# A change to a kernel

A Trainium2 kernel in Tile. Each change is traced through the code before it is run; then its result is given, and at the end why.

## The inputs

From the reference program:

~~~python
D_MODEL = 2048
BATCH = 1
SEQ = 256
DEPTH = 2
CTX_LEN = 256
GRID_W = 64
Q_BLOCK = 128
ROPE_THETA = 10000.0
EPS = 1e-6
GQA_HEADS = 8
GQA_KV_HEADS = 2
GQA_GROUP = GQA_HEADS // GQA_KV_HEADS
GQA_HEAD_DIM = 128
GQA_WIDTH = GQA_HEADS * GQA_HEAD_DIM
MLA_HEADS = 8
MLA_NOPE_DIM = 128
MLA_ROPE_DIM = 64
MLA_QK_DIM = MLA_NOPE_DIM + MLA_ROPE_DIM
MLA_V_DIM = 128
MLA_Q_RANK = 512
MLA_KV_RANK = 512
MLA_WIDTH = MLA_HEADS * MLA_V_DIM
D_MIX = GQA_WIDTH + MLA_WIDTH
IN_SIZES = (GQA_WIDTH, GQA_KV_HEADS * GQA_HEAD_DIM, GQA_KV_HEADS * GQA_HEAD_DIM, GQA_WIDTH,
            MLA_Q_RANK, MLA_KV_RANK, MLA_ROPE_DIM, MLA_WIDTH)
D_IN = GQA_WIDTH + 2 * GQA_KV_HEADS * GQA_HEAD_DIM + GQA_WIDTH + MLA_Q_RANK + MLA_KV_RANK + MLA_ROPE_DIM + MLA_WIDTH
kernel_name = "hybrid_gqa_mla_prefix_dit"
_drawn_inputs = setup_inputs
def setup_inputs(seed: int = 0) -> dict:
    key = jax.random.key(seed)
    ks = jax.random.split(key, 16)
    f = jnp.float32
    nrm = lambda k, shape, s: jax.random.normal(k, shape, f) * s
    return {
        "x": nrm(ks[0], (BATCH, SEQ, D_MODEL), 1.0),
        "c": nrm(ks[1], (BATCH, D_MODEL), 1.0),
        "ctx": nrm(ks[2], (BATCH, CTX_LEN, D_MODEL), 1.0),
        "c_ctx": nrm(ks[3], (D_MODEL,), 1.0),
        "w_ada": nrm(ks[4], (DEPTH, D_MODEL, 3 * D_MODEL), 0.5 * D_MODEL ** -0.5),
        "b_ada": nrm(ks[5], (DEPTH, 3 * D_MODEL), 0.01),
        "norm_g": 1.0 + nrm(ks[6], (DEPTH, D_MODEL), 0.02),
        "w_in": nrm(ks[7], (DEPTH, D_MODEL, D_IN), D_MODEL ** -0.5),
        "q_gain": 1.0 + nrm(ks[8], (DEPTH, GQA_HEAD_DIM), 0.02),
        "k_gain": 1.0 + nrm(ks[9], (DEPTH, GQA_HEAD_DIM), 0.02),
        "cq_gain": 1.0 + nrm(ks[10], (DEPTH, MLA_Q_RANK), 0.02),
        "ckv_gain": 1.0 + nrm(ks[11], (DEPTH, MLA_KV_RANK), 0.02),
        "w_uq": nrm(ks[12], (DEPTH, MLA_Q_RANK, MLA_HEADS * MLA_QK_DIM), MLA_Q_RANK ** -0.5),
        "w_ukv": nrm(ks[13], (DEPTH, MLA_KV_RANK, MLA_HEADS * (MLA_NOPE_DIM + MLA_V_DIM)), MLA_KV_RANK ** -0.5),
        "w_out": nrm(ks[14], (DEPTH, D_MIX, D_MODEL), D_MIX ** -0.5),
        "final_g": 1.0 + nrm(ks[15], (D_MODEL,), 0.02),
    }
def setup_inputs(seed=0):
    import zlib
    import numpy as np
    out = dict(_drawn_inputs(seed))
    spreads = {}
    factors = {'ctx': 3.851,
     'b_ada': 8.0,
     'norm_g': 8.0,
     'q_gain': 8.0,
     'k_gain': 8.0,
     'cq_gain': 8.0,
     'ckv_gain': 8.0,
     'w_uq': 3.664,
     'final_g': 2.746}
    for name, (base, spread) in spreads.items():
        noise = np.random.default_rng([zlib.crc32(name.encode()), seed]).standard_normal(out[name].shape)
        drawn = base * np.exp(spread * noise) if base else spread * noise
        out[name] = __import__('jax').numpy.asarray(drawn.astype(out[name].dtype))
    for name, factor in factors.items():
        out[name] = (out[name] * factor).astype(out[name].dtype)
    return out
~~~

## The kernel

This version passes the check below. Parts that the changes do not touch are left out, as marked.

~~~python
from contextlib import ExitStack, nullcontext
from itertools import islice
import numpy as np
import concourse.bass as bass
import concourse.tile as tile
from concourse import mybir
F32 = mybir.dt.float32
F32R = mybir.dt.float32r
BF16 = mybir.dt.bfloat16
AF = mybir.ActivationFunctionType
ALU = mybir.AluOpType
AX = mybir.AxisListType
PSUM = bass.MemoryType.PSUM
DRAM = bass.MemoryType.DRAM
P = 128
D = 2048
KT = D // P
DEPTH = 2
EPS = 1e-6
LAT, CTX = (0, 1), (2, 3)
ALL = (0, 1, 2, 3)
C_KV, C_Q, C_GA, C_CQ, C_CKV, C_GM = 1024, 0, 1536, 2560, 3072, 3648
K_ID, K_SEL, K_MC, K_MS, K_N = 0, 128, 132, 260, 388
V_QG, V_KG, V_NG, V_BSH, V_BSC, V_BG, V_N = 0, 128, 256, 272, 288, 304, 320
NB_BLK, NB_RAW, NB_HI, NB_LO, NB_RAD = 14, 4, 3, 2, 2
NB_PT, NB_P, NB_TMP = 2, 3, 4
NB_ACC, NB_ATT = 4, 4
MV = 1
SH, SL = 1, 2
LC = 4
W2 = 0
BG4 = 0.0
FP = "11101110"
POOL_LO = 4
NG = 2
BG0, BG1, BG2 = 1.1, 0.9, 0.3
BGS = 4.1
BG3 = 0.5
TCKW = {"schedule_with_timeline_sim": True}
def fr(ap):
    return ap.bitcast(F32)
class Net:
    def __init__(self, ctx, tc, a):
        self.tc, self.nc, self.a = tc, tc.nc, a
        ep = lambda name, **kw: ctx.enter_context(tc.tile_pool(name=name, **kw))
        self.cp = ep("cp", bufs=1)
        self.bp = ep("bp", bufs=NB_BLK)
        self.wp = ep("wp", bufs=NB_HI)
        self.tp = ep("tp", bufs=2)
        self.sp = ep("sp", bufs=24)
        self.ps = ep("ps", bufs=1, space=PSUM)
        self.dp = ep("dp", bufs=1, space=DRAM)
        self.n = 0
        self.bg = []
        self.sums, self.ada_l1 = {}, False
        self.bg_rate = 0.0
        self.bg_due = 0.0
        self.nlo = self.nw = 0
        self.start = True
        self.ra = self.order = None
        self.fast = False
    def nm(self, s):
        self.n += 1
        return f"{s}_{self.n}"
    def blk(self, s, dt=F32):
        return self.bp.tile([P, 2048], dt, tag="blk", name=self.nm(s))
    def tmp(self, s="tmp"):
        return self.tp.tile([P, 512], F32, tag="tmp", name=self.nm(s), bufs=NB_TMP)
    def sm(self, *shape):
        n = int(np.prod(shape))
        t = self.sp.tile([P, 16], F32, tag="sm", name=self.nm("sm"))[:, :n]
        if len(shape) == 2:
            t = t.rearrange("p (a b) -> p a b", a=shape[0])
        return t
    def bank(self, tag):
        bufs = {"acc": NB_ACC, "att": NB_ATT}[tag]
        return self.ps.tile([P, 512], F32, tag=tag, name=self.nm(tag), bufs=bufs)
    def raw(self, src, k, w, tag="raw"):
        t = self.wp.tile([P, 1024], F32, tag=tag, name=self.nm(tag), bufs=NB_RAW if tag == "raw" else NB_RAD)
        v = t[:, : k * w].rearrange("p (k n) -> p k n", k=k)
        after = self.ra if self.start else self.last if tag == "rad" else None
        with self.tc.issue_after(after.ins) if after else nullcontext():
            i = self.nc.sync.dma_start(out=v, in_=src.rearrange("(k p) n -> p k n", p=P))
        if tag == "raw":
            self.last = i
        return t, v
    def behind(self, on=True):
        return self.tc.issue_after(self.last.ins) if on else nullcontext()
    def wtile(self, src, k, w):
        nc = self.nc
        self.nw += 1
        t = self.raw(src, k, w, "rad" if self.start and self.nw % 3 == 0 else "raw")[0][:, : k * w]
        h = self.wp.tile([P, 1024], F32R, tag="hi", name=self.nm("hi"))[:, : k * w]
        lo = self.wp.tile([P, 1024], F32R, tag="lo", name=self.nm("lo"), bufs=NB_LO)[:, : k * w]
        self.nlo += 1
        e = nc.gpsimd if POOL_LO and self.nlo % POOL_LO == 0 else nc.vector
        n = k * w
        for z in range(SH):
            c = slice(z * n // SH, (z + 1) * n // SH)
            nc.scalar.copy(h[:, c], t[:, c])
        for z in range(SL):
            c = slice(z * n // SL, (z + 1) * n // SL)
            e.tensor_tensor(out=lo[:, c], in0=t[:, c], in1=fr(h[:, c]), op=ALU.subtract)
        self.bg_due += self.bg_rate
        while self.bg and self.bg_due >= 1.0:
            self.bg_due -= 1.0
            self.bg_step()
        if not self.bg:
            self.bg_due = 0.0
        v = lambda z: z.rearrange("p (k n) -> p k n", k=k)
        return v(h), v(lo)
    def bg_step(self):
        while self.bg:
            try:
                next(self.bg[0])
                return
            except StopIteration:
                self.bg.pop(0)
    def bg_flush(self, n=0):
        while len(self.bg) > n:
            self.bg_step()
    def mm3(self, out, lhs, rhs, first, last):
        (ah, al), (bh, bl) = lhs, rhs
        mm = self.nc.tensor.matmul
        mm(out, lhsT=ah, rhs=bh, start=first, stop=False)
        mm(out, lhsT=al, rhs=bh, start=False, stop=False)
        return mm(out, lhsT=ah, rhs=bl, start=False, stop=last)
    def split(self, hi, lo, src):
        self.nc.scalar.copy(hi, src)
        self.nc.vector.tensor_tensor(out=lo, in0=src, in1=fr(hi), op=ALU.subtract)
    def rsqrt(self, out, ss, n, d):
        shape = list(ss.shape)
        t = self.sm(*shape[1:])
        self.nc.gpsimd.tensor_scalar(out=t, in0=ss, scalar1=d / n, scalar2=EPS * d, op0=ALU.mult, op1=ALU.add)
        h = self.nhalf[:, : int(np.prod(shape[1:]))]
        if len(shape) == 3:
            h = h.rearrange("p (a b) -> p a b", a=shape[1])
        self.nc.gpsimd.tensor_tensor(out=out, in0=t, in1=h, op=ALU.pow)
    def setup(self):
        nc, a = self.nc, self.a
        cv = self.cp.tile([P, KT, 2], F32, name="cv")
        nc.sync.dma_start(out=cv, in_=a["cv"])
        self.nhalf = self.cp.tile([P, 16], F32, name="nhalf")
        nc.gpsimd.memset(self.nhalf, -0.5)
        self.ones = self.cp.tile([P, P], F32, name="ones")
        nc.gpsimd.memset(self.ones, 1.0)
        self.scp = self.cp.tile([P, KT, 34], F32, name="scp")
        nc.gpsimd.memset(self.scp, 0.0)
        nc.scalar.activation(self.scp[:, :, 2:4], cv, AF.Silu)
    def constants(self):
        nc, a = self.nc, self.a
        k = self.cp.tile([P, K_N], F32, name="k")
# ... lines 153 to 158 left out
        for l in range(DEPTH):
            self.vec.append(self.cp.tile([P, V_N], F32, name=f"vec{l}"))
            self.mod.append([self.cp.tile([P, KT, 2], F32, name=f"mod{l}{j}") for j in range(2)])
            self.gate_d.append(self.dp.tile([2, D], F32, name=f"gate_d{l}"))
        self.y_d = [self.dp.tile([P, 4, 512], F32, name=f"y_d{c}") for c in range(2)]
        self.xres = self.dp.tile([2 * P, D], F32, name="xres")
    def ada_store(self, l, kind, f, c0):
        nc = self.nc
        k0, n = c0 // P, f.shape[1]
        wide = lambda o: self.vec[l][:, o + k0 : o + k0 + n].unsqueeze(2).broadcast_to([P, n, 2])
        out = self.mod[l][kind][:, k0 : k0 + n, :]
        nc.vector.tensor_tensor(out=out, in0=f, in1=wide(V_BSC if kind else V_BSH), op=ALU.add)
        if kind:
            nc.vector.scalar_tensor_tensor(out=out, in0=out, scalar=1.0, in1=wide(V_NG), op0=ALU.add, op1=ALU.mult)
    def ada_pe(self, l, c0, w, ahead=False):
        nc = self.nc
        n = 2048 // w
        at = [(kind, m) for kind in (1, 0) for m in range(0, KT, n)]
        def load(kind, m):
            r = self.blk("ra").rearrange("p (k n) -> p k n", k=n)
            wa = self.a["w_ada0"][m * P : (m + n) * P, kind * D + c0 : kind * D + c0 + w]
            self.ra = nc.sync.dma_start(out=r, in_=wa.rearrange("(k p) n -> p k n", p=P))
            return r
        rs = {}
        if ahead:
            rs = {z: load(*z) for z in at}
            yield
        ps = self.bank("att")[:, :w]
        for kind, m in at:
            r = rs[kind, m] if ahead else load(kind, m)
            for i in range(n):
                g = i % 4
                o = 2 if kind else 0
                nc.tensor.matmul(
                    ps[32 * g : 32 * g + 32, :],
                    lhsT=self.scp[:, m + i, o : o + 32],
                    rhs=r[:, i, :],
                    start=kind == 1 and m + i < 4,
                    stop=kind == 0 and m + i >= 12,
                )
            if (kind, m) != at[-1]:
                yield
        part = self.tmp("part")[:, :w]
        nc.scalar.copy(part, ps)
        n = w // P
        f = self.bank("att")[:, : 4 * n].rearrange("p (k v) -> p k v", k=n)
        for i in range(n):
            nc.tensor.matmul(f[:, i, :], lhsT=part[:, i * P : (i + 1) * P], rhs=self.sel, start=True, stop=True)
        for kind in (1, 0):
            o = 0 if kind else 2
            self.ada_store(l, kind, f[:, :, o : o + 2], c0)
        yield
    def cb_tile(self):
        return self.tp.tile([P, 2, 1024], F32, tag="cb", name=self.nm("cb"), bufs=1)
    def ada_half(self, half, work):
        nc = self.nc
        cb = self.cb_tile()
        hs = slice(half * 1024, half * 1024 + 1024)
        with self.behind():
            nc.sync.dma_start(out=cb, in_=self.a["cr"][:, hs].partition_broadcast(P))
        nc.scalar.activation(cb, cb, AF.Silu)
        for l, kind, vs in work:
            if (l, kind) not in self.sums:
                self.sums[l, kind] = [self.cp.tile([P, KT, len(vs)], F32, name=self.nm("as"), tag=f"as{kind}{h}") for h in range(2)]
            out = self.sums[l, kind][half]
            r0 = (0 if l == 0 else D + kind * D)
            for k in range(KT):
                r = self.raw(self.a["w_adaT"][r0 + k * P : r0 + (k + 1) * P, hs], 1, 1024, "rad")[1][:, 0, :]
                for v in vs:
                    o = out[:, k, v : v + 1]
                    for i in range(NG):
                        cs = slice(i * 1024 // NG, (i + 1) * 1024 // NG)
                        junk = self.tp.tile([P, 1024 // NG], BF16, tag="junk", name=self.nm("junk"), bufs=1)
                        nc.vector.tensor_tensor_reduce(
                            out=junk, in0=r[:, cs], in1=cb[:, v, cs], scale=1.0, scalar=o if i else 0.0, op0=ALU.mult, op1=ALU.add, accum_out=o
                        )
                yield
    def ada_done(self, l, kind):
        nc = self.nc
        s0, s1 = self.sums[l, kind]
        nv = s0.shape[2]
        nc.vector.tensor_tensor(out=s0, in0=s0, in1=s1, op=ALU.add)
        if kind < 2:
            self.ada_store(l, kind, s0, 0)
            return
        g = self.tmp("g")[:, : nv * KT].rearrange("p (v k) -> p v k", v=nv)
        b = self.vec[l][:, V_BG : V_BG + KT].unsqueeze(1).broadcast_to([P, nv, KT])
        nc.vector.tensor_tensor(out=g, in0=s0.rearrange("p k v -> p v k"), in1=b, op=ALU.add)
        ps = self.bank("att")[: nv * KT, :P]
        nc.tensor.transpose(ps, g.rearrange("p v k -> p (v k)"), self.ident)
        o = self.tmp("gr")[: nv * KT, :P]
        nc.vector.tensor_copy(o, ps)
        nc.sync.dma_start(out=self.gate_d[l].rearrange("v (k p) -> (v k) p", p=P)[: nv * KT, :], in_=o)
    def ada_rest(self):
        b, m = (0, 1), [(1, 1, (0, 1)), (1, 0, (0, 1))]
        yield from self.ada_half(0, [(0, 2, b)])
        yield from self.ada_half(1, [(0, 2, b)])
        self.ada_done(0, 2)
        with self.behind():
            self.nc.sync.dma_start(out=self.vec[1], in_=self.a["vecs"][1])
        yield from self.ada_half(1, m)
        yield from self.ada_half(0, m)
        self.ada_done(1, 1)
        self.ada_done(1, 0)
        self.ada_l1 = True
        yield from self.ada_half(0, [(1, 2, (0,))])
        yield from self.ada_half(1, [(1, 2, (0,))])
        self.ada_done(1, 2)
    def ssq(self, x, out):
        for i in range(4):
            self.ssq1(x[:, i * 512 : (i + 1) * 512], out[:, i : i + 1])
    def ssq1(self, x, out):
        self.nc.scalar.activation(self.tmp("junk"), x, AF.Square, accum_out=out)
    def xnorm(self, x, ss4):
        nc = self.nc
        ss, r = self.sm(1), self.sm(1)
        nc.vector.tensor_reduce(out=ss, in_=ss4, axis=AX.X, op=ALU.add)
        self.rsqrt(r, ss, D, 1.0)
        nc.vector.tensor_scalar(out=x, in0=x, scalar1=r, scalar2=None, op0=ALU.mult)
    def stream(self):
        nc = self.nc
        fs = [self.v4t(self.blk("xT")) for _ in range(4)]
        b = self.bank("acc")
        for i in range(0, KT, 2):
            f = fs[i // 4][:, i % 4 : i % 4 + 2, :]
            nc.sync.dma_start(out=f, in_=self.a["xT"][i * P : (i + 2) * P, :].rearrange("(k p) t -> p k t", p=P))
            t = [self.tmp("sq") for _ in range(2)]
            for k in range(2):
                nc.scalar.activation(t[k], f[:, k, :], AF.Square)
            nc.vector.tensor_tensor(out=t[0], in0=t[0], in1=t[1], op=ALU.add)
            for j in ALL:
                nc.tensor.matmul(b[:, j : j + 1], lhsT=t[0][:, j * P : (j + 1) * P], rhs=self.ones[:, 0:1], start=i == 0 and j == 0, stop=i == KT - 2 and j == 3)
        ss, r = self.sm(4), self.sm(4)
        nc.vector.tensor_copy(ss, b[:, 0:4])
        self.rsqrt(r, ss, D, 1.0)
        wide = lambda z, a: z.unsqueeze(a).broadcast_to([P, 4, P])
        d = self.tmp("d")
        nc.vector.tensor_tensor(out=d.rearrange("p (t c) -> p t c", t=4), in0=wide(self.ident, 1), in1=wide(r, 2), op=ALU.mult)
        b = self.bank("acc")
        nc.tensor.matmul(b, lhsT=self.ones, rhs=d, start=True, stop=True)
        rb = self.cp.tile([P, 512], F32, name="rb")
        nc.scalar.copy(rb, b)
        return fs, rb
    def mod_T(self, k0, n, s, f, rb):
        nc = self.nc
        hi, lo = self.hT[k0 // 4]
        cs = slice(s * 256, s * 256 + 256)
        for k in range(k0, k0 + n):
            shift, scale = (self.mod[0][j][:, k, s : s + 1] for j in range(2))
            x, h, l = (z[:, k % 4, cs] for z in (f, hi, lo))
            nc.vector.scalar_tensor_tensor(out=x, in0=x, scalar=scale, in1=rb[:, cs], op0=ALU.mult, op1=ALU.mult)
            nc.scalar.activation(h, x, AF.Identity, bias=shift)
            nc.vector.scalar_tensor_tensor(out=l, in0=x, scalar=shift, in1=fr(h), op0=ALU.add, op1=ALU.subtract)
    def mod_part(self, l, k0, s, src, f):
        hi, lo = self.hT[k0 // 4]
        cs = slice(s * 256, s * 256 + 256)
        n = src.shape[1]
        for i in range(n):
            shift, scale = (self.mod[l][j][:, k0 + i, s : s + 1] for j in range(2))
            if i < MV:
                self.nc.vector.tensor_scalar(out=f[:, i, :], in0=src[:, i, :], scalar1=scale, scalar2=shift, op0=ALU.mult, op1=ALU.add)
            else:
                self.nc.scalar.activation(f[:, i, :], src[:, i, :], AF.Identity, bias=shift, scale=scale)
        j = k0 % 4
        self.split(hi[:, j : j + n, cs], lo[:, j : j + n, cs], f)
    def xT_pair(self, k0, xs):
        b = self.bank("att").rearrange("p (k t) -> p k t", k=2)
        for k in range(2):
            for t in range(2):
                self.nc.tensor.transpose(b[:, k, t * P : (t + 1) * P], xs[t][:, (k0 + k) * P : (k0 + k + 1) * P], self.ident)
        return b
    def norm_stream(self, l, s, xs):
        for k0 in range(0, KT, 2):
            b = self.xT_pair(k0, xs)
            self.mod_part(l, k0, s, b, self.tp.tile([P, 2, 256], F32, tag="p", name=self.nm("f"), bufs=NB_P))
    def h(self, kt, c):
        hi, lo = self.hT[kt // 4]
        return hi[:, kt % 4, c], lo[:, kt % 4, c]
    def proj_tok(self, l, c0, w, kts, ts, evac):
        wi = self.a["w_in"][l]
        banks = {}
        kts = list(kts)
        n = min(2, len(kts))
        for i in range(0, len(kts), n):
            k0 = kts[i]
            wh, wl = self.wtile(wi[k0 * P : (k0 + n) * P, c0 : c0 + w], n, w)
            for t in ts:
                if i == 0:
                    banks[t] = self.bank("acc")
                for k in range(n):
                    self.mm3(
                        banks[t][:, :w],
                        self.h(k0 + k, slice(t * P, t * P + P)),
                        (wh[:, k, :], wl[:, k, :]),
                        i == 0 and k == 0,
                        i == len(kts) - n and k == n - 1,
                    )
                if i == len(kts) - n:
                    evac(t, banks[t][:, :w])
    def proj_feat(self, l, c0, n, kts, out, mode, silu):
        nc = self.nc
        wi = self.a["w_in"][l]
        banks = [self.bank("acc") for _ in range(4)]
        kts = list(kts)
        m = min(2, len(kts))
        for k0 in kts[::m]:
            wh, wl = self.wtile(wi[k0 * P : (k0 + m) * P, c0 : c0 + 512], m, 512)
            for f in range(4):
                fs = slice(f * P, f * P + P)
                for k in range(m):
                    self.mm3(
                        banks[f][:, :n],
                        (wh[:, k, fs], wl[:, k, fs]),
                        self.h(k0 + k, slice(0, n)),
                        k0 == kts[0] and k == 0,
                        k0 == kts[-m] and k == m - 1,
                    )
                if k0 == kts[-m]:
                    self.evac_into(lambda f: out[:, f, :n], mode)(f, banks[f][:, :n])
        if silu:
            nc.scalar.activation(out[:, :, :n], out[:, :, :n], AF.Silu)
    def evac_into(self, dst, mode):
        nc = self.nc
        def f(t, ps):
            o = dst(t)
            if mode == "add":
                nc.vector.tensor_tensor(out=o, in0=ps, in1=o, op=ALU.add)
            elif t % 2:
                nc.scalar.copy(o, ps)
            else:
                nc.vector.tensor_copy(o, ps)
        return f
# ... lines 391 to 407 left out
    def tables(self, l):
# ... lines 409 to 412 left out
        for o in (V_QG, V_KG):
            g = self.vec[l][:, o : o + P]
            gc = self.cp.tile([P, 2, P], F32, name=self.nm("gc"), tag=f"gc{o}")
            gs = self.cp.tile([P, 2, P], F32, name=self.nm("gs"), tag=f"gs{o}")
# ... lines 417 to 426 left out
    def head_ss(self, x, heads, out, n, d):
        nc = self.nc
        t = self.tmp("sq")[:, : heads * P]
        ss = self.sm(heads)
        nc.scalar.activation(t, x, AF.Square)
        nc.vector.tensor_reduce(out=ss, in_=t.rearrange("p (h c) -> p h c", h=heads), axis=AX.X, op=ALU.add)
        self.rsqrt(out, ss, n, d)
    def gain_rope(self, x, heads, t, tab):
        gc, gs, g = tab
        if t in LAT:
            self.rope(x, heads, 64, gc[:, t, :], gs[:, t, :], x)
        else:
            v = x.rearrange("p (h c) -> p h c", h=heads)
            self.nc.gpsimd.tensor_tensor(out=v, in0=v, in1=g.unsqueeze(1).broadcast_to([P, heads, P]), op=ALU.mult)
    def transposed(self, x, n, hi, lo):
        b = self.bank("att")[:, : n * P].rearrange("p (n t) -> p n t", n=n)
        for i in range(n):
            self.nc.tensor.transpose(b[:, i, :], x[:, i * P : (i + 1) * P], self.ident)
        self.split(hi, lo, b)
    def post_q(self, acc, c, t, qT):
        x = acc[:, t, :]
        self.head_ss(x, 4, self.scq[:, t, 4 * c : 4 * c + 4], P, float(P))
        self.gain_rope(x, 4, t, self.tab[0])
        ts = slice(t * P, t * P + P)
        self.transposed(x, 4, qT[0][:, :, ts], qT[1][:, :, ts])
    def post_kv(self, acc, t):
        nc = self.nc
        x = acc[:, t, 0:256]
        r = self.sm(2)
        self.head_ss(x, 2, r, P, 1.0)
        v = x.rearrange("p (h c) -> p h c", h=2)
        nc.vector.tensor_tensor(out=v, in0=v, in1=r.unsqueeze(2).broadcast_to([P, 2, P]), op=ALU.mult)
        self.gain_rope(x, 2, t, self.tab[1])
        ts = slice(t * P, t * P + P)
        self.transposed(x, 2, self.kT[:, 0, :, ts], self.kT[:, 1, :, ts])
        self.split(self.v[:, 0, t, :], self.v[:, 1, t, :], acc[:, t, 256:512])
    def lat_ss(self, x, out, d):
        ss = self.sm(1)
        self.ssq1(x, ss)
        self.rsqrt(out, ss, 512, d)
    def post_cq(self, acc, t, cqT):
        x = acc[:, t, :]
        self.lat_ss(x, self.scm[:, t : t + 1], 192.0)
        self.nc.gpsimd.tensor_tensor(out=x, in0=x, in1=self.lg, op=ALU.mult)
        ts = slice(t * P, t * P + P)
        self.transposed(x, 4, cqT[0][:, :, ts], cqT[1][:, :, ts])
    def post_ckv(self, acc, kr, t, ckvT):
        nc = self.nc
        x = acc[:, t, :]
# ... lines 476 to 478 left out
        ts = slice(t * P, t * P + P)
# ... lines 480 to 489 left out
    def softmax(self, s, score, sc):
        nc = self.nc
        ks = slice(0, 512) if s == 0 else slice(256, 512)
        nk = ks.stop - ks.start
        l, nb = self.sm(2), self.sm(2)
        pr, banks = [], []
        for j in range(2):
            if s == 0 or j == 0:
                b = self.bank("att")
                t = self.tp.tile([P, 512], F32, tag="p", name=self.nm("p"), bufs=NB_P)
            c = slice(0, 512) if s == 0 else slice(j * nk, j * nk + nk)
            banks.append(b[:, c])
            pr.append(t[:, c])
            qs = slice((2 * s + j) * P, (2 * s + j + 1) * P)
            for i, (q, k) in enumerate(score):
                self.order = nc.tensor.matmul(banks[j], lhsT=q[:, qs], rhs=k[:, ks], start=i == 0, stop=i == len(score) - 1)
        groups = ((0,), (1,)) if s == 0 else ((0, 1),)
        for js in groups:
            c = slice(js[0], js[-1] + 1)
            v = banks[js[0]].unsqueeze(1) if s == 0 else b.rearrange("p (a k) -> p a k", a=2)
            nc.vector.tensor_reduce(out=nb[:, c], in_=v, axis=AX.X, op=ALU.max)
            nc.vector.scalar_tensor_tensor(out=nb[:, c], in0=nb[:, c], scalar=-1.0, in1=sc[:, c], op0=ALU.mult, op1=ALU.mult)
            for j in js:
                nc.scalar.activation(pr[j], banks[j], AF.Exp, bias=nb[:, j : j + 1], scale=sc[:, j : j + 1], accum_out=l[:, j : j + 1])
            nc.vector.reciprocal(l[:, c], l[:, c])
            for j in js:
                nc.gpsimd.tensor_scalar(out=pr[j], in0=pr[j], scalar1=l[:, j : j + 1], scalar2=1.0, op0=ALU.mult, op1=ALU.mult)
        return pr
    def mix(self, s, pr, vh, y):
        nc = self.nc
        kts = (0, 1, 2, 3) if s == 0 else (2, 3)
        pts = []
        for i in range(0, len(kts), 2):
            b = self.bank("att").rearrange("p (k t) -> p k t", k=2)
            for k in range(2):
                for j in range(2):
                    nc.tensor.transpose(b[:, k, j * P : (j + 1) * P], pr[j][:, (i + k) * P : (i + k + 1) * P], self.ident)
            pt = [self.tp.tile([P, 2, 256], F32R, tag=f"pt{z}", name=self.nm("pt"), bufs=NB_PT) for z in range(2)]
            self.split(pt[0], pt[1], b)
            pts += [(pt[0][:, k, :], pt[1][:, k, :]) for k in range(2)]
        o = self.bank("acc" if self.fill else "att")[:, :256]
        for i, kt in enumerate(kts):
            self.order = self.mm3(o, vh(kt), pts[i], i == 0, i == len(kts) - 1)
        yo = y[:, s * 256 : s * 256 + 256]
        nc.vector.tensor_tensor(out=yo, in0=o, in1=yo, op=ALU.mult)
    def attend(self, units, fill=None, prev=None, last=True):
        step = lambda: next(fill, None) if fill else None
        self.fill = fill and not last
        for i, u in enumerate(units + [None] * last):
            cur = (u, self.softmax(*u[:3])) if u else None
            if FP[2 * i % 8] == "1":
                step()
            if prev:
                (s, _, _, vh, y), pr = prev
                self.mix(s, pr, vh, y)
                if FP[(2 * i + 1) % 8] == "1":
                    step()
            prev = cur
        return prev
    @staticmethod
    def three(a, b):
        return [(a[0], b[0]), (a[1], b[0]), (a[0], b[1])]
    def gqa_heads(self, c, qT, g, streams):
        vh = lambda kt: (self.v[:, 0, kt, c * P : (c + 1) * P], self.v[:, 1, kt, c * P : (c + 1) * P])
        units = []
        for i in range(4):
            score = self.three([z[:, i, :] for z in qT], [self.kT[:, z, c, :] for z in range(2)])
            for s in streams:
                units.append((s, score, self.scq[:, 2 * s : 2 * s + 2, 4 * c + i], vh, g[:, i, :]))
        self.attend(units)
    def twice(self, parts, h0, n):
        x = self.tmp("tw")[:, : n * P]
        v = x.rearrange("p (h w c) -> p h w c", h=n, w=2)
        ins = [z[:, h0 * 64 : (h0 + n) * 64].rearrange("p (h c) -> p h c", h=n).unsqueeze(2).broadcast_to([P, n, 2, 64]) for z in parts]
        if len(ins) == 2:
            self.nc.gpsimd.tensor_tensor(out=v, in0=ins[0], in1=ins[1], op=ALU.add)
        else:
            self.nc.vector.tensor_copy(v, ins[0])
        return x
    def post_qr(self, t, ps):
        nc = self.nc
        parts = (ps,)
        if t in LAT:
            parts = self.rope(ps, 8, 32, self.cos_m[:, t, :], self.sin_m[:, t, :], None)
        ts = slice(t * P, t * P + P)
        for g in range(2):
            x = self.twice(parts, 4 * g, 4)
            b = self.bank("att").rearrange("p (h t) -> p h t", h=4)
            for i in range(4):
                nc.tensor.transpose(b[:, i, :], x[:, i * P : (i + 1) * P], self.ident)
            o = self.qrT[g][:, :, ts]
            nc.scalar.copy(o, b)
            nc.vector.tensor_tensor(out=o[64:128], in0=b[64:128], in1=fr(o[64:128]), op=ALU.subtract)
    def mla_qr(self, l, ts):
        wq = self.a["w_uq"][l]
        banks = {}
        for k0 in (0, 2):
            wh, wl = self.wtile(wq[k0 * P : (k0 + 2) * P, 1024:1536], 2, 512)
            for t in ts:
                if k0 == 0:
                    banks[t] = self.bank("acc")
                for k in range(2):
                    cs = slice(t * P, t * P + P)
                    self.mm3(
                        banks[t],
                        (self.cqT[0][:, k0 + k, cs], self.cqT[1][:, k0 + k, cs]),
                        (wh[:, k, :], wl[:, k, :]),
                        k0 == 0 and k == 0,
                        k0 == 2 and k == 1,
                    )
        for t in ts:
            self.post_qr(t, banks[t])
    def mla_pair(self, l, p, nq):
# ... lines 603 to 629 left out
        return (kn, vm, qn), steps()
    def after(self, i):
        return self.tc.issue_after(i.ins) if i else nullcontext()
    def mla_heads(self, p, kvq, g, streams, *fill):
        kn, vm, qn = kvq
        units = []
        for i in range(2):
            score = self.three([qn[:, z, i, :] for z in range(2)], [kn[:, z, i, :] for z in range(2)])
            qr = self.qrT[p // 2][:, 2 * (p % 2) + i, :]
            score += [(qr[0:64], self.krT[0:64, 0, :]), (qr, self.krT[:, 1, :])]
            vh = lambda kt, i=i: (vm[:, 0, kt, i * P : (i + 1) * P], vm[:, 1, kt, i * P : (i + 1) * P])
            for s in streams:
                units.append((s, score, self.scm[:, 2 * s : 2 * s + 2], vh, g[:, 2 * (p % 2) + i, :]))
        return self.attend(units, *fill)
    def split_y(self, g):
        hi, lo = self.pairT("y")
        for i in range(4):
            self.split(hi[:, i, :], lo[:, i, :], g[:, i, :])
        return hi, lo
    def split_y2(self, ga, gb):
        hi, lo = self.pairT("y")
        r = []
        for z, g in ((0, ga), (1, gb)):
            hl = [w.rearrange("p n t -> p (n t)")[:, z * 1024 : z * 1024 + 1024].rearrange("p (n t) -> p n t", n=4) for w in (hi, lo)]
            for i in range(4):
                self.split(hl[0][:, i, :], hl[1][:, i, :], g[:, i, :])
            r.append(hl)
        return r
    def out_proj(self, *args):
        for _ in self.out_steps(*args):
            pass
    def out_steps(self, l, c, heads, ys, ts, xs, done=None, apart=False):
        nc = self.nc
        wo = self.a["w_out"][l]
# ... lines 664 to 669 left out
        order = [(h0, t) for h0 in h0s for t in ts]
        if apart:
            order = [z for z in order if z[0] < h0s[-2]] + [(h0, t) for t in ts for h0 in h0s[-2:]]
        banks, w, last = {}, {}, None
# ... lines 674 to 702 left out
    def layer_common(self, l):
        nc = self.nc
        self.tab = self.tables(l)
        self.scq = self.cp.tile([P, 4, 8], F32, name=self.nm("scq"), tag="scq")
        self.scm = self.cp.tile([P, 4], F32, name=self.nm("scm"), tag="scm")
    def lat_gain(self, l, i):
        self.lg = self.tmp("lg")
        self.nc.sync.dma_start(out=self.lg, in_=self.a["lat_gain"][l][:, i, :])
    v4t = staticmethod(lambda z: z.rearrange("p (t c) -> p t c", t=4))
    def new_kv(self):
        kT = self.blk("kT", F32R)
        self.kT = kT.rearrange("p (z h t) -> p z h t", z=2, h=2)
        vv = self.blk("v", F32R)
        self.v = vv.rearrange("p (z t c) -> p z t c", z=2, t=4)
    def pairT(self, s, n=512, dt=F32R):
        if n == 256:
            v = self.blk(s, dt).rearrange("p (z n t) -> p z n t", z=2, n=4)
            return [v[:, 0], v[:, 1]]
        return [self.blk(s, F32R).rearrange("p (n t) -> p n t", n=4) for _ in range(2)]
    def new_krT(self):
        self.krT = self.cp.tile([P, 2, 512], F32R, name=self.nm("krT"), tag="krT")
    def layer0(self):
# ... lines 725 to 728 left out
        bgs = [[self.ada_pe(l, P * p[0], P * len(p), len(p) <= 1)] for p in parts]
        self.hT = [None] * 4
        self.constants()
        fs, rb = self.stream()
        next(bgs[0][0])
        nc.sync.dma_start(out=self.vec[0], in_=a["vecs"][0])
        self.bg += bgs[0]
        self.bg_flush()
        def modulated(p):
            for k0 in p[::2]:
                if k0 % 4 == 0:
                    self.hT[k0 // 4] = self.pairT("h")
                for s in (0, 1):
                    self.mod_T(k0, min(2, len(p)), s, fs[k0 // 4], rb)
        modulated(parts[0])
        acc = {}
        kr = self.cp.tile([P, 4, 64], F32, name="kr0", tag="kr")
        def run(name, kts, mode, post=None):
            if name not in acc:
                acc[name] = self.v4t(self.cb_tile().rearrange("p v k -> p (v k)") if name == "q0" else self.blk(name))
            dst = acc[name]
            whole = lambda t: dst[:, t, :]
            if name == "ckv":
                self.proj_tok(l, C_CKV, 288, kts, ALL, self.evac_into(lambda t: dst[:, t, 0:288], mode))
                e1 = self.evac_into(lambda t: dst[:, t, 288:512], mode)
                e2 = self.evac_into(lambda t: kr[:, t, :], mode)
                def ev(t, ps):
                    e1(t, ps[:, :224])
                    e2(t, ps[:, 224:288])
                    if post:
                        post(t)
                self.proj_tok(l, C_CKV + 288, 288, kts, ALL, ev)
            elif name == "g0":
                self.proj_feat(l, C_GA, 512, kts, dst, mode, KT - 1 in kts)
            else:
                c0 = {"kv": C_KV, "q0": C_Q, "q1": C_Q + 512, "cq": C_CQ}[name]
                e = self.evac_into(whole, mode)
                def ev(t, ps):
                    e(t, ps)
                    if post:
                        post(t)
                self.proj_tok(l, c0, 512, kts, ALL, ev)
        for p, nxt, bg in zip(parts, parts[1:], bgs[1:]):
            self.bg += bg
            if len(nxt) <= 1 and p[0] >= W2:
                for g in bg:
                    next(g)
            if p[0] == LC:
                self.layer_common(l)
            self.bg_rate = BGS
            todo = True
            for j in ("kv", "q0", "q1", "g0"):
                run(j, p, "add" if p[0] else "copy")
                if todo and not self.bg:
                    modulated(nxt)
                    todo = False
            if todo:
                self.bg_flush()
                modulated(nxt)
        self.start = False
        self.bg_rate = BG0
        self.bg += [self.ada_rest()]
        rest = parts[-1]
        self.new_kv()
        run("kv", rest, "add", lambda t: self.post_kv(acc["kv"], t))
        gs = [None] * 4
        def gate(i):
            if i == 0:
                run("g0", rest, "add")
                gs[0] = acc["g0"]
                return
            gs[i] = self.v4t(self.blk("g"))
            c0 = C_GA + 512 * i if i < 2 else C_GM + 512 * (i - 2)
            self.proj_feat(l, c0, 512, range(KT), gs[i], "copy", True)
        for c in range(2):
            qT = self.pairT("qT")
            run(f"q{c}", rest, "add", lambda t: self.post_q(acc[f"q{c}"], c, t, qT))
            gate(c)
            self.gqa_heads(c, qT, gs[c], (0, 1))
            nc.sync.dma_start(out=self.y_d[c], in_=gs[c])
        gate(2)
        full = range(KT)
        self.lat_gain(l, 0)
        cq = acc["cq"] = self.v4t(self.blk("cq"))
        self.cqT = self.pairT("cqT")
        run("cq", full, "copy", lambda t: self.post_cq(cq, t, self.cqT))
        self.lat_gain(l, 1)
        ckv = acc["ckv"] = self.v4t(self.blk("ckv"))
        self.ckvT = self.pairT("ckvT")
        self.new_krT()
        run("ckv", full, "copy", lambda t: self.post_ckv(ckv, kr, t, self.ckvT))
        gate(3)
        self.bg_rate = BG1
        self.qrT = self.pairT("qr")
        self.mla_qr(l, ALL)
        self.order = prev = None
        nxt, fill = self.mla_pair(l, 0, 512)
        for p in range(4):
            for _ in fill:
                pass
            cur = nxt
            if p < 3:
                nxt, fill = self.mla_pair(l, p + 1, 512)
            else:
                for c in range(2):
                    gs[c] = self.v4t(self.blk("y"))
                    nc.sync.dma_start(out=gs[c], in_=self.y_d[c])
                ys = [self.split_y(gs[i]) for i in range(3)]
                xn = [None] * 4
                ss4 = {t: self.sm(4) for t in ALL}
                def done(t, c, xc):
                    if t in LAT:
                        nc.sync.dma_start(out=self.xres[t * P : (t + 1) * P, c * 512 : (c + 1) * 512], in_=xc)
                    self.ssq1(xc, ss4[t][:, c : c + 1])
                self.bg_rate = BG3
                first = self.out_steps(l, 0, (0, 16), ys, (2, 3, 0, 1), xn, done)
                fill = islice(first, 6)
            prev = self.mla_heads(p, cur, gs[2 + p // 2], (0, 1), fill, prev, p == 3)
        self.order = None
        ys.append(self.split_y(gs[3]))
        for t in (2, 3, 0, 1):
            src = a["x"] if t in LAT else a["ctx"]
            xn[t] = self.blk("xn")
            nc.sync.dma_start(out=xn[t], in_=src[(t % 2) * P : (t % 2 + 1) * P, :])
        for _ in fill:
            pass
        for _ in first:
            pass
        for c in (1, 2):
            self.out_proj(l, c, (0, 16), ys, (2, 3, 0, 1), xn, done)
        while not self.ada_l1:
            self.bg_step()
        self.bg_rate = BG4
        self.hT = [self.pairT("h") for _ in range(4)]
        for s, ts in ((1, CTX), (0, LAT)):
            self.out_proj(l, 3, (0, 16), ys, ts, xn, done)
            for t in ts:
                self.xnorm(xn[t], ss4[t])
            self.norm_stream(1, s, [xn[t] for t in ts])
    def layer1(self):
        nc, a = self.nc, self.a
        l = 1
        self.bg_rate = BG4
        self.layer_common(l)
        kr = self.cp.tile([P, 4, 64], F32, name="kr1", tag="kr")
        kv, ckv = self.v4t(self.blk("kv")), self.v4t(self.blk("ckv"))
        self.new_kv()
        self.ckvT = self.pairT("ckvT")
        self.new_krT()
        full = range(KT)
        self.lat_gain(l, 1)
        for ts in (CTX, LAT):
            e = self.evac_into(lambda t: kv[:, t, :], "copy")
            def ev_kv(t, ps):
                e(t, ps)
                self.post_kv(kv, t)
            self.proj_tok(l, C_KV, 512, full, ts, ev_kv)
            self.proj_tok(l, C_CKV, 288, full, ts, self.evac_into(lambda t: ckv[:, t, 0:288], "copy"))
            e1 = self.evac_into(lambda t: ckv[:, t, 288:512], "copy")
            e2 = self.evac_into(lambda t: kr[:, t, :], "copy")
            def ev(t, ps):
                e1(t, ps[:, :224])
                e2(t, ps[:, 224:288])
                self.post_ckv(ckv, kr, t, self.ckvT)
            self.proj_tok(l, C_CKV + 288, 288, full, ts, ev)
        gs = [None] * 4
        self.bg_rate = BG2
        def gate(i):
            if i % 2 == 0:
                gs[i], gs[i + 1] = self.pairT("g", 256, F32)
            c0 = C_GA + 512 * i if i < 2 else C_GM + 512 * (i - 2)
            self.proj_feat(l, c0, 256, full, gs[i], "copy", True)
        for c in range(2):
            qT = self.pairT("qT", 256)
            q = self.v4t(self.blk("q"))
            e = self.evac_into(lambda t: q[:, t, :], "copy")
            def ev_q(t, ps):
                e(t, ps)
                self.post_q(q, c, t, qT)
            self.proj_tok(l, C_Q + 512 * c, 512, full, LAT, ev_q)
            gate(c)
            self.gqa_heads(c, qT, gs[c], (0,))
        self.cqT = self.pairT("cqT", 256)
        self.lat_gain(l, 0)
        cq = self.v4t(self.blk("cq"))
        e3 = self.evac_into(lambda t: cq[:, t, :], "copy")
        def ev_cq(t, ps):
            e3(t, ps)
            self.post_cq(cq, t, self.cqT)
# ... lines 918 to 927 left out
        self.order = None
        nxt, fill = self.mla_pair(l, 0, 256)
# ... lines 930 to 948 left out
        def done(t, c, xc):
            self.ssq1(xc, ss4[t][:, c : c + 1])
            cs = slice(c * 512, c * 512 + 512)
            if c < 3:
                nc.gpsimd.tensor_tensor(out=xg[t][:, cs], in0=xc, in1=fg[:, cs], op=ALU.mult)
# ... lines 954 to 965 left out
def build(tc, a):
    with ExitStack() as ctx:
        net = Net(ctx, tc, a)
        net.setup()
        net.layer0()
        net.layer1()
def _rope(n, dim):
    rows = n // 64
    row = np.repeat(np.arange(rows, dtype=np.float32), 64)
    col = np.tile(np.arange(64, dtype=np.float32), rows)
    nf = dim // 4
    inv = (np.float64(10000.0) ** (-np.arange(nf, dtype=np.float64) / nf)).astype(np.float32)
    ang = np.concatenate([row[:, None] * inv[None], col[:, None] * inv[None]], axis=-1).astype(np.float64)
    c, s = np.cos(ang).astype(np.float32), np.sin(ang).astype(np.float32)
    return np.concatenate([c, c], axis=1), np.concatenate([-s, s], axis=1)
def _consts():
    k = np.zeros((P, K_N), np.float32)
    k[:, K_ID : K_ID + P] = np.eye(P)
    for g in range(4):
        for v in range(4):
            k[32 * g + v, K_SEL + v] = 1.0
    tok = lambda z: z.reshape(2, P, -1).transpose(1, 0, 2).reshape(P, -1)
    c, s = _rope(256, 64)
    k[:, K_MC : K_MC + 128] = tok(c)
    k[:, K_MS : K_MS + 128] = tok(s)
    c, s = _rope(256, 128)
    return k, np.concatenate([tok(c), tok(s)], axis=1).reshape(P, 4, P)
def layout(x, c, ctx, c_ctx, w_ada, b_ada, norm_g, w_in, q_gain, k_gain, cq_gain, ckv_gain, w_uq, w_ukv, w_out, final_g):
    A = lambda z: np.asarray(z)
# ... lines 995 to 1019 left out
def declare(nc, arrays):
    a = {k: nc.dram_tensor(f"in_{k}", v.shape, mybir.dt.from_np(v.dtype), kind="ExternalInput").ap() for k, v in arrays.items()}
    a["out"] = nc.dram_tensor("out_0", (256, D), F32, kind="ExternalOutput").ap()
    return a
def kernel(**inputs):
    import concourse.bacc as bacc
    from concourse.bass_utils import run_bass_kernel_spmd
    arrays = layout(**inputs)
    nc = bacc.Bacc("TRN2", target_bir_lowering=False, num_devices=1)
    a = declare(nc, arrays)
    with tile.TileContext(nc, **TCKW) as tc:
        build(tc, a)
    r = run_bass_kernel_spmd(nc, [{f"in_{k}": v for k, v in arrays.items()}], core_ids=[0])
    return r.results[0]["out_0"].reshape(1, 256, D)
~~~

## The check

Each version is built for the chip and then run in the instruction-level simulator with its race detector on. The run must end, and the outputs must be finite and agree with the reference within bounds. A version can fail by a data race, a semaphore race, a deadlock, NaN or inf, wrong values, a read of memory that it has not written, or a refusal by the build. The simulator fills memory that was never written with NaN and refuses most reads of bytes that still belong to an earlier tile. Tile gives a tile its slot at its first write; tiles of one tag take their slots in the order in which the code first writes them, while other ready work may be reordered; a deadlock over slots is found when the kernel is built.

## Change 1, to the kernel above

~~~diff
--- before.py
+++ after.py
@@ -25,17 +25,11 @@
 NB_BLK, NB_RAW, NB_HI, NB_LO, NB_RAD = 14, 4, 3, 2, 2
 NB_PT, NB_P, NB_TMP = 2, 3, 4
 NB_ACC, NB_ATT = 4, 4
-MV = 1
-SH, SL = 1, 2
-LC = 4
-W2 = 0
-BG4 = 0.0
-FP = "11101110"
-POOL_LO = 4
+FILL = (1, 0, 1, 0, 1, 1, 1, 0)
+POOL_LO = 5
 NG = 2
-BG0, BG1, BG2 = 1.1, 0.9, 0.3
-BGS = 4.1
-BG3 = 0.5
+QO = 3
+BGS, BG0, BG1, BG3, BG2 = 5.0, 1.3, 1.1, 0.5, 0.4
 TCKW = {"schedule_with_timeline_sim": True}
 def fr(ap):
     return ap.bitcast(F32)
@@ -58,7 +52,6 @@
         self.nlo = self.nw = 0
         self.start = True
         self.ra = self.order = None
-        self.fast = False
     def nm(self, s):
         self.n += 1
         return f"{s}_{self.n}"
@@ -95,11 +88,8 @@
         self.nlo += 1
         e = nc.gpsimd if POOL_LO and self.nlo % POOL_LO == 0 else nc.vector
         n = k * w
-        for z in range(SH):
-            c = slice(z * n // SH, (z + 1) * n // SH)
-            nc.scalar.copy(h[:, c], t[:, c])
-        for z in range(SL):
-            c = slice(z * n // SL, (z + 1) * n // SL)
+        nc.scalar.copy(h, t)
+        for c in (slice(0, n // 2), slice(n // 2, n)):
             e.tensor_tensor(out=lo[:, c], in0=t[:, c], in1=fr(h[:, c]), op=ALU.subtract)
         self.bg_due += self.bg_rate
         while self.bg and self.bg_due >= 1.0:
@@ -189,13 +179,14 @@
             for i in range(n):
                 g = i % 4
                 o = 2 if kind else 0
-                nc.tensor.matmul(
-                    ps[32 * g : 32 * g + 32, :],
-                    lhsT=self.scp[:, m + i, o : o + 32],
-                    rhs=r[:, i, :],
-                    start=kind == 1 and m + i < 4,
-                    stop=kind == 0 and m + i >= 12,
-                )
+                with self.after(None if c0 else self.order):
+                    nc.tensor.matmul(
+                        ps[32 * g : 32 * g + 32, :],
+                        lhsT=self.scp[:, m + i, o : o + 32],
+                        rhs=r[:, i, :],
+                        start=kind == 1 and m + i < 4,
+                        stop=kind == 0 and m + i >= 12,
+                    )
             if (kind, m) != at[-1]:
                 yield
         part = self.tmp("part")[:, :w]
@@ -287,15 +278,16 @@
                 nc.scalar.activation(t[k], f[:, k, :], AF.Square)
             nc.vector.tensor_tensor(out=t[0], in0=t[0], in1=t[1], op=ALU.add)
             for j in ALL:
-                nc.tensor.matmul(b[:, j : j + 1], lhsT=t[0][:, j * P : (j + 1) * P], rhs=self.ones[:, 0:1], start=i == 0 and j == 0, stop=i == KT - 2 and j == 3)
+                ts = slice(j * P, j * P + P)
+                nc.tensor.matmul(b[:, ts], lhsT=t[0][:, ts], rhs=self.ones, start=i == 0 and j == 0, stop=i == KT - 2 and j == 3)
         ss, r = self.sm(4), self.sm(4)
-        nc.vector.tensor_copy(ss, b[:, 0:4])
+        nc.vector.tensor_copy(ss, b[:, ::P])
         self.rsqrt(r, ss, D, 1.0)
         wide = lambda z, a: z.unsqueeze(a).broadcast_to([P, 4, P])
         d = self.tmp("d")
         nc.vector.tensor_tensor(out=d.rearrange("p (t c) -> p t c", t=4), in0=wide(self.ident, 1), in1=wide(r, 2), op=ALU.mult)
         b = self.bank("acc")
-        nc.tensor.matmul(b, lhsT=self.ones, rhs=d, start=True, stop=True)
+        self.order = nc.tensor.matmul(b, lhsT=self.ones, rhs=d, start=True, stop=True)
         rb = self.cp.tile([P, 512], F32, name="rb")
         nc.scalar.copy(rb, b)
         return fs, rb
@@ -315,7 +307,7 @@
         n = src.shape[1]
         for i in range(n):
             shift, scale = (self.mod[l][j][:, k0 + i, s : s + 1] for j in range(2))
-            if i < MV:
+            if i == 0:
                 self.nc.vector.tensor_scalar(out=f[:, i, :], in0=src[:, i, :], scalar1=scale, scalar2=shift, op0=ALU.mult, op1=ALU.add)
             else:
                 self.nc.scalar.activation(f[:, i, :], src[:, i, :], AF.Identity, bias=shift, scale=scale)
@@ -537,26 +529,30 @@
         self.fill = fill and not last
         for i, u in enumerate(units + [None] * last):
             cur = (u, self.softmax(*u[:3])) if u else None
-            if FP[2 * i % 8] == "1":
+            if FILL[2 * i % 8]:
                 step()
             if prev:
                 (s, _, _, vh, y), pr = prev
                 self.mix(s, pr, vh, y)
-                if FP[(2 * i + 1) % 8] == "1":
+                if FILL[2 * i % 8 + 1]:
                     step()
             prev = cur
         return prev
     @staticmethod
     def three(a, b):
         return [(a[0], b[0]), (a[1], b[0]), (a[0], b[1])]
-    def gqa_heads(self, c, qT, g, streams):
+    def gqa_heads(self, c, qT, g, streams, more=None):
         vh = lambda kt: (self.v[:, 0, kt, c * P : (c + 1) * P], self.v[:, 1, kt, c * P : (c + 1) * P])
         units = []
         for i in range(4):
             score = self.three([z[:, i, :] for z in qT], [self.kT[:, z, c, :] for z in range(2)])
             for s in streams:
                 units.append((s, score, self.scq[:, 2 * s : 2 * s + 2, 4 * c + i], vh, g[:, i, :]))
-        self.attend(units)
+        n = QO if more else 0
+        prev = self.attend(units[:n], last=False) if n else None
+        if n:
+            more(1)
+        self.attend(units[n:], prev=prev)
     def twice(self, parts, h0, n):
         x = self.tmp("tw")[:, : n * P]
         v = x.rearrange("p (h w c) -> p h w c", h=n, w=2)
@@ -770,10 +766,9 @@
                 self.proj_tok(l, c0, 512, kts, ALL, ev)
         for p, nxt, bg in zip(parts, parts[1:], bgs[1:]):
             self.bg += bg
-            if len(nxt) <= 1 and p[0] >= W2:
-                for g in bg:
-                    next(g)
-            if p[0] == LC:
+            if len(nxt) == 1:
+                next(bg[0])
+            if p[0] == 4:
                 self.layer_common(l)
             self.bg_rate = BGS
             todo = True
@@ -800,11 +795,18 @@
             gs[i] = self.v4t(self.blk("g"))
             c0 = C_GA + 512 * i if i < 2 else C_GM + 512 * (i - 2)
             self.proj_feat(l, c0, 512, range(KT), gs[i], "copy", True)
+        qTs = {}
+        def queries(c):
+            qTs[c] = self.pairT("qT")
+            run(f"q{c}", rest, "add", lambda t: self.post_q(acc[f"q{c}"], c, t, qTs[c]))
+        queries(0)
         for c in range(2):
-            qT = self.pairT("qT")
-            run(f"q{c}", rest, "add", lambda t: self.post_q(acc[f"q{c}"], c, t, qT))
+            if c == 0 and QO == 0:
+                queries(1)
             gate(c)
-            self.gqa_heads(c, qT, gs[c], (0, 1))
+            if c == 0 and QO == 1:
+                queries(1)
+            self.gqa_heads(c, qTs[c], gs[c], (0, 1), queries if c == 0 and QO >= 2 else None)
             nc.sync.dma_start(out=self.y_d[c], in_=gs[c])
         gate(2)
         full = range(KT)
@@ -858,7 +860,7 @@
             self.out_proj(l, c, (0, 16), ys, (2, 3, 0, 1), xn, done)
         while not self.ada_l1:
             self.bg_step()
-        self.bg_rate = BG4
+        self.bg_rate = 0.0
         self.hT = [self.pairT("h") for _ in range(4)]
         for s, ts in ((1, CTX), (0, LAT)):
             self.out_proj(l, 3, (0, 16), ys, ts, xn, done)
@@ -868,7 +870,7 @@
     def layer1(self):
         nc, a = self.nc, self.a
         l = 1
-        self.bg_rate = BG4
+        self.bg_rate = 0.0
         self.layer_common(l)
         kr = self.cp.tile([P, 4, 64], F32, name="kr1", tag="kr")
         kv, ckv = self.v4t(self.blk("kv")), self.v4t(self.blk("ckv"))
~~~

### Trace

1. Hunks in order.
   - Constants: `FP` becomes the tuple `FILL`, `POOL_LO` goes 4 to 5, the rates rise, and `QO = 3` is new.
   - `self.fast` is dropped.
   - `wtile`: the two-half `lo` loop is written out and `h` stays one copy (tags hi, lo).
   - `ada_pe`: its matmuls gain `self.after(...)` (an att bank).
   - `stream`: the sum matmuls widen from 1 to 128 columns in one acc bank, `ss` is read with `b[:, ::P]`, and `self.order` is set.
   - `mod_part`: `i < MV` becomes `i == 0`.
   - `attend` indexes `FILL`.
   - `gqa_heads` gains `more`, called after three units.
   - `layer0`: `queries(c)` and `qTs` replace the inline qT; the bg condition is simplified (blk, acc and att tags).
   - `self.bg_rate = 0.0` replaces `BG4`.

2. `wtile` and `mod_part`. With `SH, SL = 1, 2` the old loops gave one full copy and halves `0:n/2` and `n/2:n`. The new text gives exactly those. `MV = 1` made `i < 1`, the same as `i == 0`. `BG4` was 0.0. `POOL_LO = 5` only moves which subtraction runs on GpSimd, and both operands are in SBUF. All equal.

3. `stream`. For i = 0, j = 0..3 write columns 0:128, 128:256, 256:384 and 384:512 of one 2 KiB bank, with `start` only at j = 0. The Trainium skill (PSUM) states that `first_mm` clears the bits of the whole bank on the written quadrants and that a later matmul overwrites where the bit is clear. So j = 1..3 overwrite at i = 0, and i = 2..14 add. Each of the 128 columns in block j is the row sum for its token. `b[:, ::P]` takes columns 0, 128, 256 and 384, matching the four entries of `ss`. `self.ones` is [P, P], set by `memset` in `setup`. Correct values.

4. `ada_pe`. Is `self.order` bound when read? It is `None` in `__init__` and is set at the end of `stream`. The matmuls run after `next(bgs[0][0])` or in `bg_flush`, which are traced after `stream()`. Only `c0 == 0` takes the edge, and `self.after` accepts `None`. The stream matmul it follows needs `xT`, `ident` and `r`, none of which is produced by the ada matmuls, so the edge makes no circle. The exact parts are in left-out lines.

5. `FILL`. Indices `2 * i % 8` and `2 * i % 8 + 1` stay in 0..7. Fewer steps run inside `attend`, but `for _ in fill: pass` drains the remainder before `cur = nxt`, and the `islice` plus `first` are drained too. No reader runs ahead of its producer.

6. `queries`. The closure uses its own parameter c, and `qTs[c]` is set before `run`. `acc["q0"]` and `acc["q1"]` were created in the parts loop, and `queries(0)` keeps its old place before gate(0). Values are fine; what moved is `queries(1)`, now called by `more(1)` in the middle of head group 0.

7. Count blk slots (14) at that call.
   - `self.hT` holds four `pairT("h")` tiles, two blocks each: 8. All are still needed by gate(1), gate(2) and later projections.
   - `new_kv`: kT and v, 2. Needed by units 3..7.
   - `acc["q1"]`: 1 (q0 lives in the cb tile instead).
   - `gs[0] = acc["g0"]`: 1, needed until the `y_d[0]` store after `gqa_heads`.
   - `qTs[0]`: 2, read by the scores of units 3..7, which are traced after `more(1)`.

   Total 14. `acc["kv"]` is freed after `post_kv`, and `xT` after the last `modulated`. `qTs[1]` needs two more, 16 in all. Previously qT for c = 1 was written after group 0 had finished with its own qT.

8. Can a slot come free before the qT1 writes? q1's last readers are the transposes in `post_q` for t = 0..3. These write only att banks, so q1 can be released once all four have run. That gives one slot to `qT` hi. One is still missing for lo.

9. Could ready work, units 3..7, run first and release `qTs[0]`? Each unit opens with `b = self.bank("att")`, and att has `NB_ATT` = 4 banks, first written in code order. `transposed` in `post_q` takes one att bank for each t, so t = 0..3 come before unit 3 in that order. Each is released only after `self.split(hi, lo, b)`, where `lo` is computed from `src`, the PSUM bank. The lo tile has no slot, so none of the four banks is released. Unit 3's score matmul then has no att bank.

10. Could something else break the ring? `mix` of unit 2 is traced after `more(1)` and also takes att banks, so it stands behind the same four. The g0 store needs every mix. The hT tiles wait on gate(1), traced later still, whose `gs[1]` also needs a blk slot after qT1 in tag order. Background steps from `ada_rest` use rad, cb, junk, tmp and att, among others; none frees a blk tile. The earlier softmax banks (units 0..2) are released by their Exp and only make room for the four transposes. The acc banks of the projection are evacuated into q1 and hold nothing else.

11. The ring: qT1 lo waits for a blk slot; the slot waits for the last score reading `qTs[0]`; that score waits for an att bank; the att banks wait for the split that writes qT1 lo. No other order satisfies the tag rule, so it holds on every schedule. The remaining hunks keep values and legality. The forecast is a deadlock over slots, found while the kernel is built.

Verdict before the run: it deadlocks (chance of passing: 4 in 100).

### Result

The version deadlocked.

~~~text
DeadlockException: Deadlock detected!
Tile att_471_2357 (needed by I-2359, InstMatmult from kernel.py::497) is waiting for a slot of tag 'att' of pool 'ps' (bufs=4); all of that tag's slots are held by att_454_2277, att_460_2304, att_464_2326, att_468_2348.
Tile qT_423_2184 (needed by I-2283, InstTensorTensor from kernel.py::120) is waiting for a slot of tag 'blk' of pool 'bp' (bufs=14); all of that tag's slots are held by g0_63_382, h_120_667, h_121_668, h_210_1166, h_211_1167, h_247_1399, h_248_1400, h_32_239, h_33_240, kT_279_1635, qT_328_1810, qT_329_1811, qT_422_2183, v_280_1636.
Tile acc_691_3313 (needed by I-3344, InstMatmult from kernel.py::115) is waiting for a slot of tag 'acc' of pool 'ps' (bufs=4); all of that tag's slots are held by acc_527_2599, acc_528_2600, acc_529_2601, acc_530_2602.
Tile raw_753_3583 (needed by I-3584, InstDMACopy from kernel.py::76) is waiting for a slot of tag 'raw' of pool 'wp' (bufs=4); all of that tag's slots are held by raw_716_3409, raw_724_3450, raw_737_3501, raw_745_3542.
Tile hi_725_3452 (needed by I-3454, InstTensorCopy from kernel.py::91) is waiting for a slot of tag 'hi' of pool 'wp' (bufs=3); all of that tag's slots are held by hi_696_3319, hi_709_3370, hi_717_3411.
Tile lo_718_3412 (needed by I-3414, InstTensorTensor from kernel.py::93) is waiting for a slot of tag 'lo' of pool 'wp' (bufs=2); all of that tag's slots are held by lo_697_3320, lo_710_3371.
If the tiles on a line above must be live at the same time, raise bufs= for their tag or give some of them another tag.
  line 1032, in kernel: with tile.TileContext(nc, **TCKW) as tc:
~~~

## Trying a fix

Step 11's ring stands: `qT_423` is the waiting lo tile, `qT_328`/`qT_329` are `qTs[0]`, and `att_471` is unit 3's score bank behind four `post_q` banks. `QO = 3` set it off. Group 0 has eight units; only `QO = 8` puts every `qTs[0]` reader before `queries(1)`.

~~~diff
--- before.py
+++ after.py
@@ -29,5 +29,5 @@
 POOL_LO = 5
 NG = 2
-QO = 3
+QO = 8
 BGS, BG0, BG1, BG3, BG2 = 5.0, 1.3, 1.1, 0.5, 0.4
 TCKW = {"schedule_with_timeline_sim": True}
~~~

All eight score groups now take att banks before `post_q` of head group 1, so both `qTs[0]` blocks can come free and the live count stays 14. The last mix still follows `queries(1)` and keeps one `p` tile, which the queries do not need. `gs[1]` can take the slot of q1. The risk is a later fault, hidden until now, from `FILL` or the new background rates in left-out steps. Chance of passing: 86 in 100.

The patched version passed the check.

The run confirms that the ring is gone and that nothing hidden by it fails this check; the patched version was not run on a chip. It cures the fault. "only `QO = 8`" is too narrow: any `QO` of 8 or more slices alike. Only the last mix still follows `queries(1)`, so interleaving is given up. By the same count `QO` from 0 to 7 stays unsafe. `FILL` and the rates were not tested alone.

## Why change 1 failed

The deciding rule comes from "The check": tiles of one tag are first written in code order, and a deadlock over slots is found at build. Other ready work may move, but not past a tile of its own tag that stands earlier. Before the change, `gqa_heads` ran `self.attend(units)` in one call and the `qT` pair of c = 1 was made after the call for c = 0, so every score that reads the old pair came before the new pair.

On a chip. The build stops while the instructions are being ordered, so no program exists and nothing reaches a chip.

The trace in hindsight. The forecast was right. Steps 7 to 9 decided it: 8 + 2 + 1 + 1 + 2 = 14 live blocks, `q1` giving up one slot, and four `att` banks held by unfinished splits.

One phrase in step 1 is too wide: it says that the rates rise, but `BG3` stays 0.5.

The patched version keeps `FILL`, `POOL_LO = 5`, the rates, the widened `stream` sums and the `self.after` edge in `ada_pe`. Its pass settles the doubts of steps 2 to 5 for this check, taken together. Step 4 notes that the exact `parts` list is in left-out lines.

To carry over. When a change moves a producer into the middle of a consumer loop, count the live tiles of its tag at that point. If slots are short, check whether the work that would free one must itself wait behind the stalled producer, for a slot of any tag or for its data.
